# A change to a kernel

A Trainium2 kernel in raw Bass. Each change is traced through the code before it is run; then its result is given, and at the end why.

## The inputs

From the reference program:

~~~python
D_MODEL = 1024
BATCH = 1
SEQ = 256
DEPTH = 1
MIX_WIDTH = 256
CONV_K = 3
GMLP_GROUPS = 4
GMLP_CHUNK = 128
HEAD_DIM = 64
SB_HEADS = MIX_WIDTH // HEAD_DIM
FOX_HEADS = MIX_WIDTH // HEAD_DIM
Q_BLOCK = 128
N_BRANCH = 4
FFN_HIDDEN = -(-8 * D_MODEL // (3 * 256)) * 256
EPS = 1e-6
IN_SPLIT_SIZES = (MIX_WIDTH, MIX_WIDTH, MIX_WIDTH, 2 * MIX_WIDTH, MIX_WIDTH, MIX_WIDTH, MIX_WIDTH,
                  MIX_WIDTH, MIX_WIDTH, MIX_WIDTH, FOX_HEADS, N_BRANCH * D_MODEL)
N_IN = sum(IN_SPLIT_SIZES)
GRID_W = 64
CTX_LEN = 256
N_HEADS = 8
HEAD_DIM_2 = D_MODEL // 16
QK_W = N_HEADS * 2 * HEAD_DIM_2
V_W = N_HEADS * 2 * HEAD_DIM_2
ATTN_SCALE = HEAD_DIM_2 ** -0.5
ROT_FREQS = HEAD_DIM_2 // 4
ROPE_BASE = 10000.0
LAMBDA_STD = 0.1
F_GROUPS = 4
F_GROUP_DIM = D_MODEL // 8
F_W = F_GROUPS * F_GROUP_DIM
Q_OFF = 0
K_OFF = Q_OFF + QK_W
V_OFF = K_OFF + QK_W
F_OFF = V_OFF + V_W
GA_OFF = F_OFF + F_W
GF_OFF = GA_OFF + D_MODEL
PROJ_W = GF_OFF + D_MODEL
N_GROUPS = 4
def setup_inputs(seed=0):
    out = dict(first_inputs(seed))
    for name, value in second_inputs(seed + 1).items():
        if name != "x":
            out[name + "_2"] = value
    return out
def setup_inputs(seed=0):
    import zlib
    import numpy as np
    out = dict(_drawn_inputs(seed))
    spreads = {}
    factors = {'gmlp_ln_g': 5.027,
     'gmlp_ln_b': 8.0,
     'fox_q_norm_g': 7.164,
     'fox_k_norm_g': 6.886,
     'b_mod_2': 3.91,
     'norm1_g_2': 8.0,
     'norm2_g_2': 7.775,
     'lam_q1_2': 64.0,
     'lam_k1_2': 64.0,
     'lam_q2_2': 6.037,
     'lam_k2_2': 5.57,
     'subln_g_2': 8.0,
     'b_router_group_2': 8.0,
     'b_router_expert_2': 8.0,
     'final_g_2': 8.15}
    for name, (base, spread) in spreads.items():
        noise = np.random.default_rng([zlib.crc32(name.encode()), seed]).standard_normal(out[name].shape)
        drawn = base * np.exp(spread * noise) if base else spread * noise
        out[name] = __import__('jax').numpy.asarray(drawn.astype(out[name].dtype))
    for name, factor in factors.items():
        out[name] = (out[name] * factor).astype(out[name].dtype)
    return out
~~~

## The kernel

This version passes the check below. Parts that the changes do not touch are left out, as marked.

~~~python
from contextlib import ExitStack
import numpy as np
import concourse.bass as bass
from concourse import mybir
F32 = mybir.dt.float32
F32R = mybir.dt.float32r
ALU = mybir.AluOpType
ACT = mybir.ActivationFunctionType
AX = mybir.AxisListType
P = 128
D = 1024
SEQ = 256
KT = D // P
TT = SEQ // P
MIX = 256
FFN = 2816
FT_TILES = FFN // P
FFN_GROUPS = -(-FFN // 512)
# ... lines 19 to 30 left out
COL = 512
# ... lines 32 to 60 left out
    row = (tok // 64).astype(np.float32)
# ... lines 62 to 77 left out
    at, start = {}, 0
    for name, a in parts.items():
        at[name] = (start, a.shape[1])
# ... lines 81 to 83 left out
RESIDENT = TABLE_AT["slots"][0]
FIRST_TABLES = TABLE_AT["ones"][0]
ROWS = {}
for _name, _n in (("norm_mix_g", 8), ("norm_ffn_g", 8), ("norm1_g_2", 8), ("norm2_g_2", 8),
                  ("b_mod_2", 48), ("w_conv", 6), ("subln_g_2", 1)):
    ROWS[_name] = (sum(n for _, n in ROWS.values()), _n)
N_ROWS = sum(n for _, n in ROWS.values())
# ... lines 91 to 99 stand in the diff
        return w[:, start:start + n].rearrange("(k p) n -> p k n", p=P)
    w_in, w_ffn, w_in2, w_mod = a["w_in"][0], a["w_ffn_in"][0], a["w_in_2"][0], a["w_mod_2"]
    out = [("in", cols(w_in, s, min(COL, GATE_RAW - s))) for s in W_IN_STARTS]
    def features(kind, part, j):
        if part in (3, 4):
            own = w_mod[D * part + COL * (j // 4):D * part + COL * (j // 4 + 1), :].rearrange("(p k) n -> p k n", k=4)
            return "mod", own[:, j % 4:j % 4 + 2, :]
        return "mod", w_mod[D * part + P * j:D * part + P * (j + 2), :].rearrange("(k p) n -> p k n", p=P)
    mods = [features(*m) for m in MODS]
    def next_mods(n):
        return [mods.pop(0) for _ in range(n)]
    for i in range(8):
        out.append(("gate", cols(w_in, GATE_RAW + COL * i)))
        out += next_mods(GATE_MODS[i])
    wb = a["w_branch"][0].rearrange("n c d -> (n c) d")
    out += [("branch", cols(wb, COL * h)) for h in range(2)]
    out.append(("kc", cols(w_in2, K_OFF)))
    for h in range(2):
        out.append(("out1", cols(a["w_out"][0], COL * h)))
        out += next_mods(OUT1_MODS[h])
    out.append(("kc", cols(w_in2, K_OFF + COL)))
    wo = a["w_ffn_out"][0]
    def ffn(kind, i):
        n = min(COL, FFN - COL * i)
        if kind == "ffn_o":
            return kind, wo[COL * i:COL * i + n, :].rearrange("(k p) n -> p k n", p=P)
        return kind, cols(w_ffn, COL * i + (FFN if kind == "ffn_u" else 0), n)
# ... lines 127 to 143 stand in the diff
    out += [("out2_" + part, cols(a["w_out_2"][0, k:k + COL], COL * h)) for part, k, h in quarters]
    return out
def plan_late(a):
    gate, up, down = (a[f"w_exp_{n}_2"][0] for n in ("gate", "up", "down"))
    whole = {}
    for e in range(NEXP):
        whole["gate", e] = gate[e].rearrange("(h p k) n -> p h k n", p=P, k=4)
# ... lines 151 to 153 left out
    for e in range(NEXP + 1):
        if e < NEXP:
            order += [("gate", e, 0), ("up", e, 0), ("gate", e, 1), ("up", e, 1)]
# ... lines 157 to 159 left out
def plan_units(chunks):
    pieces, units, of_chunk = [], [], []
    for c, (name, src) in enumerate(chunks):
# ... lines 163 to 166 left out
        maker = None if not split else "dve" if name in ("in", "gate", "branch", "out1", "kc", "vc", "ffn_g", "ffn_u", "ffn_o", "ao_a", "ao_b", "out2_a", "out2_b") else "pool"
        of_chunk.append([])
        for k0 in range(0, ks, per_piece):
            kn = min(per_piece, ks - k0)
            pieces.append(dict(chunk=c, k0=k0, ks=kn, n=n, units=[]))
            for k in range(k0, k0 + kn, per_unit):
                pieces[-1]["units"].append(len(units))
                of_chunk[c].append(len(units))
                units.append(dict(piece=len(pieces) - 1, chunk=c, k0=k, ks=min(per_unit, k0 + kn - k), n=n, maker=maker))
    counts = dict(split=0, dve=0, pool=0, used=0)
    for u, unit in enumerate(units):
        if unit["maker"]:
# ... lines 179 to 182 left out
            if chunks[unit["chunk"]][0] in ("ao_a", "out2_a") or u != of_chunk[unit["chunk"]][-1] and chunks[unit["chunk"]][0] != "branch":
# ... lines 184 to 186 left out
def block_pair_kernel(nc, a, out):
    chunks = plan_chunks(a)
    pieces, units, units_of = plan_units(chunks)
    index = {}
    for i, (name, _) in enumerate(chunks):
        index.setdefault(name, []).append(i)
# ... lines 193 to 195 left out
    ctx = ExitStack()
    with ctx:
        def sb(name, shape, dt=F32):
            return ctx.enter_context(nc.sbuf_tensor(name, shape, dt))
        sems = {}
        def sem(name):
            if name not in sems:
                sems[name] = ctx.enter_context(nc.semaphore(name))
            return sems[name]
# ... lines 205 to 212 left out
        acts = sb("acts", [P, 10240], F32R)
        c_rows = nc.alloc_sbuf_tensor_at("c_rows", [P, 2, D], F32, offset=acts_base + 4 * 8192)
        late = nc.alloc_sbuf_tensor_at("late_ring", [P, 9 * SLOT], F32, offset=late_base)
        assert nc.sbuf_base >= late_base + 4 * 9 * SLOT
# ... lines 217 to 221 left out
        assert spent + TT * D <= TABLE_AT["rev"][0]
# ... lines 223 to 236 left out
        PG = ctx.enter_context(nc.psum_tensor("gemm_ps", [P, 4, 512], F32))
        PM = ctx.enter_context(nc.psum_tensor("mix_ps", [P, 4, 512], F32))
        def at(start, *dims):
            n = int(np.prod(dims))
            v = arena[:, start:start + n]
            if len(dims) == 1:
                return v
            names = "abcd"[:len(dims)]
            return v.rearrange(f"p ({' '.join(names)}) -> p {' '.join(names)}", **dict(zip(names, dims)))
# ... lines 246 to 273 left out
        lamv = at(18968, 4, HD)
        XN = at(11800, TT, D)
        JUNK = at(14872, D)
        TMP = at(14872, TT, COL)
        TF = at(0, KT, SEQ)
        SILU = at(9472, 2, 4, SEQ)
# ... lines 280 to 285 stand in the diff
        SG2 = at(10240, 2, TT, D)
        O = at(14336, TT, D)
        FN = at(14336, TT, COL)
        DT = at(15360, 2, 512)
        PP = at(16384, 2, 2, 512)
        RAW = at(16384, 2, 2, SEQ)
# ... lines 292 to 382 left out
        def after(u, n=3):
# ... lines 384 to 394 left out
        step = {}
        n_steps = 0
        for name, n in (("in", 6), ("gate", 8), ("branch", 8), ("kc0", 1), ("out1", 2), ("kc1", 1), ("ffn", 12), ("ctx2", 2), ("vc", 2), ("q", 2), ("k", 2), ("v", 2), ("f", 1), ("g2", 4),
# ... lines 398 to 405 left out
        made = [sem("pair0_made"), sem("pair1_made")]
        freed = [sem("pair0_freed"), sem("pair1_freed")]
        def pair_wait(eng, p, bank):
            eng.wait_ge(made[p % 2], 2 * (p // 2) + 1 + bank)
        def pair_free_wait(eng, p):
            if p >= 2:
# ... lines 412 to 417 stand in the diff
        FEATS_TURNED, WS_TURNED = PG[:, 2, 0:N_ROWS], PG[:, 3, :]
        DOWN, TURNED = PG[:, 2 * second_pair, :], PG[:, 2 * second_pair + 1, :]
        def down_bank(e):
            return DOWN if e < NEXP - 1 else up_bank(NEXP - 2)
        def gathered_to(g, q):
            return PM[:, q, :] if g == 0 else DOWN
# ... lines 424 to 427 left out
        TURN = {"x1": 0, "ctx": 1, "merged": 2, "x2": 3, "ctx2": 4, "x3": 5, "heads": 6, "y2": 7, "x4": 8}
        HIGH_BEFORE = {"x1": 0, "ctx": 1, "merged": 3, "x2": 5, "ctx2": 6, "x3": 7, "heads": 8, "y2": 10}
        def turned_to(name, k):
            if name == "ctx2":
                return bank(step["ctx2"] + k // 4, k % 4 // 2)[:, k % 2 * SEQ:(k % 2 + 1) * SEQ]
# ... lines 433 to 435 left out
        rows_ready, turned = sem("rows_ready"), sem("turned")
        cols_dve, cols_act = sem("cols_by_vector"), sem("cols_by_scalar")
        NORM = {"x1": 0, "ctx": 1, "x2": 2, "x3": 3, "last": 4}
        squares = sem("squares")
        ctx_root, x4_root = 5, 13
        block = ctx.enter_context(nc.Block())
        def last_product(i):
# ... lines 443 to 446 left out
            if name == "mod":
                return sem("mod_dots"), c + 1
            if name == "ffn_o":
                return sem("ffn_made"), c + 1
            steps = {"branch": step["branch"] + 4 * c + 3, "out1": step["out1"] + c, "kc": step["kc1" if c else "kc0"],
                     "fo": step["y"] + 1, "ao_b": step["y"] + 3 + c, "out2_b": step["out2"] + c}
            of = {"ffn_g": gate_step, "ffn_u": up_step}
            return of_step(of[name](c) if name in of else steps[name] if name in steps else step[name] + c)
        def unit_done(u):
# ... lines 456 to 458 left out
            if chunks[unit["chunk"]][0] == "branch":
                p = step["branch"] + 4 * index["branch"].index(unit["chunk"]) + unit["k0"] // 2
# ... lines 461 to 464 left out
        def whole_chunk(half, k=KT):
# ... lines 466 to 468 left out
        def _(sp):
# ... lines 470 to 487 left out
            def load_first(c):
# ... lines 489 to 498 left out
                elif c == index["out2_a"][1]:
# ... lines 500 to 502 left out
                    for p in (step["y"] + 3, step["y"] + 4):
                        sp.wait_ge(freed[p % 2], 2 * (p // 2 + 1))
                    load_late(1)
            for i, q in enumerate(pieces):
# ... lines 507 to 514 left out
                if units_of[q["chunk"]][-1] in q["units"]:
# ... lines 516 to 521 left out
            assert [units[u]["split"] % UNITS for u in units_of[index["out2_b"][0]]] == [2, 3]
# ... lines 523 to 533 left out
            with sp.If(again == 1):
                sp.wait_ge(late_used, len(late_order))
                for i in range(TT * NEXP):
# ... lines 537 to 539 left out
                    for h in range(2):
                        sp.dma_start(whole_chunk(0)[:, 4 * h:4 * h + 4, :], expert_weights["gate", e][:, h, :, :]).then_inc(sem("rest_in"), 16)
# ... lines 542 to 550 left out
        def _(pool):
# ... lines 552 to 587 left out
            def lo_up_to(u):
                while at_unit[0] <= u:
                    if units[at_unit[0]]["maker"] == "pool":
                        make_lo(pool, at_unit[0])
                    at_unit[0] += 1
            def end_of(name, c=-1):
                return units_of[index[name][c]][-1]
# ... lines 595 to 598 left out
            norm_roots("ctx")
            norm_roots("x2")
            norm_roots("x3")
            lo_up_to(units_of[index["g2"][3]][3])
            root(ds[:, 32:40])
            lo_up_to(end_of("fo"))
            root(ds[:, 40:48])
            def gate_diagonal(n):
                if n == 0:
                    pool.wait_ge(sem("scores"), HEADS2 * TT)
                    pool.wait_ge(sem("mod_dots"), len(MODS))
# ... lines 610 to 626 left out
            lo_up_to(len(units) - 1)
            norm_roots("last")
        @block.tensor
        def _(pe):
            mm = nc.tensor.matmul
            def turn(name, src, groups=range(4)):
                j = TURN[name]
                pe.wait_ge(rows_ready, TT * (j + 1))
# ... lines 635 to 640 left out
            def cols_ready(name):
                pe.wait_ge(cols_dve, 2 * TURN[name] + 1)
                second_half.append(2 * TURN[name] + 2)
            def product(c, outs, first=True, final=True, after_unit=()):
                for n, u in enumerate(units_of[c]):
# ... lines 646 to 648 left out
            def product_unit(u, outs, first, final):
# ... lines 650 to 656 left out
                at_end = u == units_of[unit["chunk"]][-1]
# ... lines 658 to 677 left out
            def rows(p, x_of, n=COL):
                return [(bank(p, t)[:, 0:n], "rows", x_of(t), slice(0, n), True, (made[p % 2], 1)) for t in range(TT)]
            def four_cols(p, r, tiles=4):
                return [(bank(p, m // 2)[:, m % 2 * SEQ:(m % 2 + 1) * SEQ], "cols", lambda h, k: place[:, r, h, k, :],
# ... lines 682 to 690 left out
            for t in range(TT):
                pe.wait_ge(rows_ready, t + 1)
                for k in range(KT):
                    last = nc.tensor.transpose(turned_to("x1", k)[:, t * P:(t + 1) * P], XN[:, t, k * P:(k + 1) * P], ident)
# ... lines 695 to 704 left out
            def half_rows(p, b, sel, inc=1):
                return [(bank(p, b)[:, t * MIX:(t + 1) * MIX], "rows", tokens(0, t), sel, t == 0, (made[p % 2], t * inc)) for t in range(TT)]
            def half_cols(p, b, start, inc=1):
                return [(bank(p, b)[:, m * SEQ:(m + 1) * SEQ], "cols", lambda h, k: place[:, 0, h, k, :],
# ... lines 709 to 793 left out
            for c in range(8):
                pair_free_wait(pe, step["gate"] + c)
                product(index["gate"][c], rows(step["gate"] + c, lambda t: tokens(0, t)))
                if c in between:
                    between[c]()
            for half in range(2):
                if half == 1:
                    turn("ctx", CTX)
                c = index["branch"][half]
                for u in units_of[c]:
                    unit = units[u]
                    n = unit["k0"] // 2
                    p = step["branch"] + 4 * half + n
# ... lines 807 to 811 left out
                    for t in range(TT):
                        for k in range(2):
                            xh, xl = (place[:, 1, h, 2 * n + k, t * P:(t + 1) * P] for h in range(2))
                            mm(bank(p, t), xh, hi[:, k, :], start=(k == 0), stop=False)
                            mm(bank(p, t), xh, lo[:, k, :], start=False, stop=False)
                            last = mm(bank(p, t), xl, hi[:, k, :], start=False, stop=(k == 1))
# ... lines 818 to 822 left out
            def turn_merged():
                pe.wait_ge(cols_dve, 2 * TURN["ctx"] + 2)
                turn("merged", XN)
            cols_ready("ctx")
# ... lines 827 to 832 left out
            kc(1, after_unit=[lambda: None, lambda: turn("x2", XN)])
# ... lines 834 to 840 left out
            for c in range(FFN_GROUPS):
                up(index["ffn_u"][c], up_step(c), 1)
                if c + 1 < FFN_GROUPS:
# ... lines 844 to 853 left out
                product(index["ffn_o"][c], outs, first=(c == 0), final=(c == FFN_GROUPS - 1))
            cols_ready("ctx2")
            for c in range(2):
                pair_free_wait(pe, step["vc"] + c)
                product(index["vc"][c], rows(step["vc"] + c, lambda t: tokens(1, t)), after_unit=[lambda: None, lambda: turn("x3", X3_ROWS)] if c == 1 else ())
# ... lines 859 to 917 left out
            fo_outs = [(bank(y0 + half, t), "rows", tokens(None, t, src=four), slice(half * COL, (half + 1) * COL), True,
                        (made[(y0 + half) % 2], 1)) for half in range(2) for t in range(TT)]
            def fo_unit(i):
                product_unit(units_of[index["fo"][0]][i], fo_outs, True, True)
# ... lines 922 to 924 left out
            for n in range(N + 2):
                if n < N:
# ... lines 927 to 930 left out
                    product_unit(units_of[index["g2"][c]][q], rows(p, lambda t: tokens(0, t)), True, True)
# ... lines 932 to 942 left out
            def gate_spread(n):
# ... lines 944 to 946 left out
                mm(bank(p, 1), ones, DIAG.rearrange("p k n -> p (k n)"), start=True, stop=True).then_inc(made[p % 2], 2)
# ... lines 948 to 1034 left out
            def gate_and_up(e, half):
# ... lines 1036 to 1038 left out
                for k in range(4 * half, 4 * half + 4):
                    fg, fu = late_at["gate", e, k // 4], late_at["up", e, k // 4]
# ... lines 1041 to 1154 left out
            with pe.If(again == 1):
                pe.wait_ge(sem("rest_rows"), 1)
                for k in range(KT):
                    for t in range(TT):
                        last = nc.tensor.transpose(PG[:, k // 2, k % 2 * SEQ + t * P:k % 2 * SEQ + (t + 1) * P], XN3[:, t, k * P:(k + 1) * P], ident)
                last.then_inc(sem("rest_x_turned"), 1)
                pe.wait_ge(sem("rest_x"), 1)
                for i in range(TT * NEXP):
# ... lines 1163 to 1165 left out
                    for b in range(2):
                        pe.wait_ge(sem("rest_in"), 96 * i + 64)
                        for k in range(KT):
                            last = mm(PG[:, b, :], REST_T[:, k, t * P:(t + 1) * P], whole_chunk(b)[:, k, :], start=(k == 0), stop=(k == KT - 1))
                    last.then_inc(sem("rest_up"), 1)
                    pe.wait_ge(sem("rest_hidden"), i + 1)
                    for k in range(4):
                        own = REST_HROW[:, k // 2 * SEQ:(k // 2 + 1) * SEQ].rearrange("q (p k) -> q k p", k=2)[:, k % 2, :]
                        last = nc.tensor.transpose(PG[:, 2, k * P:(k + 1) * P], own, ident)
# ... lines 1175 to 1177 left out
                    for half in range(2):
                        for k in range(4):
                            last = mm(PG[:, half, :], REST_HIDDEN[:, k, :], whole_down()[:, k, half * COL:(half + 1) * COL], start=(k == 0), stop=(k == 3))
                    last.then_inc(sem("rest_down"), 1)
        @block.scalar
        def _(act):
            A = nc.scalar.activation
            chain = [0]
            def link(ins):
                chain[0] += 1
                ins.then_inc(sem("act_chain"), 1)
                act.wait_ge(sem("act_chain"), chain[0])
            at_unit = [0]
            def hi_up_to(u):
                while at_unit[0] <= min(u, len(units) - 1):
                    if units[at_unit[0]]["maker"]:
                        make_hi(act, at_unit[0])
                    at_unit[0] += 1
            def hi_for(name, c=-1):
                hi_up_to(after(units_of[index[name][c]][-1]))
            def take(p, b, out, fn=ACT.Copy, src=None, **kw):
                pair_wait(act, p, b)
                A(out, bank(p, b) if src is None else src, fn, **kw).then_inc(freed[p % 2], 1)
# ... lines 1201 to 1205 left out
            def cols(name, r, full, scale=None, shift=None):
                j = TURN[name]
                for k in range(4, KT):
                    if k % 2 == 0:
                        act.wait_ge(turned, 4 * j + k // 2 + 1)
                    src = turned_to(name, k)
                    kw = {}
                    fn = ACT.Copy
                    if scale is not None:
                        kw["scale"] = scale(k)
                    if shift is not None:
                        kw["bias"] = shift(k)
                        fn = ACT.Identity
                    link(A(full[:, k, :], src, fn, **kw))
                if name == "ctx2":
                    act.nop().then_inc(freed[(step["ctx2"] + 1) % 2], 2)
                if r is None:
                    act.nop().then_inc(cols_act, 1)
                else:
                    A(place[:, r, 0, 4:KT, :], full[:, 4:KT, :], ACT.Copy).then_inc(cols_act, 1)
# ... lines 1226 to 1250 left out
            hi_up_to(1)
            act.wait_ge(sem("consts_read"), 1)
            cols("x1", 0, TF, scale=lambda k: feat("norm_mix_g", k))
            p = step["in"]
            hi_for("in", 0)
# ... lines 1256 to 1260 left out
            hi_for("in", 1)
            pair_wait(act, p + 1, 1)
            A(U, bank(p + 1, 1), ACT.Gelu_apprx_tanh).then_inc(freed[(p + 1) % 2], 1)
            hi_for("in", 2)
            pair_wait(act, p + 2, 0)
            A(V, bank(p + 2, 0), ACT.Gelu_apprx_tanh).then_inc(sem("v_gelu"), 1)
            act.wait_ge(sem("v_gelu"), 1)
            act.nop().then_inc(freed[(p + 2) % 2], 1)
            pair_wait(act, p + 2, 1)
            A(SQ, bank(p + 2, 1), ACT.Copy).then_inc(sem("stick_qk"), 1)
            act.wait_ge(sem("stick_qk"), 1)
            act.nop().then_inc(freed[(p + 2) % 2], 1)
            hi_for("in", 3)
            pair_wait(act, p + 3, 0)
            A(SK, bank(p + 3, 0), ACT.Copy).then_inc(sem("stick_qk"), 1)
            act.wait_ge(sem("stick_qk"), 2)
            act.nop().then_inc(freed[(p + 3) % 2], 1)
            pair_wait(act, p + 3, 1)
            A(SV, bank(p + 3, 1), ACT.Copy).then_inc(sem("stick_v"), 1)
            act.wait_ge(sem("stick_v"), 1)
            act.nop().then_inc(freed[(p + 3) % 2], 1)
            hi_for("in", 4)
            for t in range(TT):
                take(p + 4, t, FQK[:, t, :])
            hi_for("in", 5)
            for t in range(TT):
                pair_wait(act, p + 5, t)
                link(A(FV[:, t, :], bank(p + 5, t)[:, 0:MIX], ACT.Copy))
                A(FR[:, t, :], bank(p + 5, t)[:, MIX:MIX + 4], ACT.Copy).then_inc(freed[(p + 5) % 2], 1)
            def hi_to(c, n):
                hi_up_to(units_of[index["gate"][c]][n])
# ... lines 1292 to 1324 left out
            for c in range(8):
                hi_for("gate", c)
                for t in range(TT):
                    take(step["gate"] + c, t, sg(c, t), ACT.Sigmoid)
                for f in between.get(c, ()):
                    f()
            act.wait_ge(sem("ctx_in"), 16)
            norm_squares("ctx", CTX, JUNK_CTX)
            hi_up_to(units_of[index["branch"][1]][0])
            for t in range(TT):
# ... lines 1335 to 1345 stand in the diff
            hi_up_to(units_of[index["out1"][0]][0])
            def take_kc(c):
                p = step["kc1" if c else "kc0"]
                for b in range(2):
                    k = 4 * c + 2 * b
                    take(p, b, KTT[:, k:k + 2, 0:SEQ], src=bank(p, b).rearrange("p (j q) -> p j q", j=2))
            take_kc(0)
            hi_for("out1", 1)
            act.wait_ge(sem("x_1"), 4)
            norm_squares("x2", x, JUNK)
            hi_up_to(units_of[index["kc"][1]][-1])
            cols("x2", 1, TF, scale=lambda k: feat("norm_ffn_g", k))
            hi_for("kc", 1)
            take_kc(1)
            for c in range(6):
                p = gate_step(c)
                if c >= 2:
                    hi_for("ffn_o", c - 2)
                hi_for("ffn_g", c)
                if c >= 2:
                    act.wait_ge(sem("ffn_hidden"), c - 1)
                for b in range(2 if c < FFN_GROUPS - 1 else 1):
                    pair_wait(act, p, b)
                    A(SILU[:, c % 2, 2 * b:2 * b + 2, :], bank(p, b), ACT.Silu).then_inc(sem("silu_done"), 1)
                    act.wait_ge(sem("silu_done"), 2 * c + b + 1)
                    act.nop().then_inc(freed[p % 2], 1 if c < FFN_GROUPS - 1 else 2)
# ... lines 1372 to 1378 stand in the diff
            norm_squares("x3", x, JUNK2)
            def take_v(name, c, t0):
                p = step[name] + c
                for t in range(TT):
# ... lines 1383 to 1389 stand in the diff
            take_v("vc", 1, 0)
            for j in range(8):
                name, c = ("q", "k")[j // 4], j % 4 // 2
                p = step[name] + c
                hi_for(name, c)
                if j >= 2:
                    act.wait_ge(sem("rope_done"), j - 1)
                pair_wait(act, p, j % 2)
                A(RAW[:, j % 2, :, :], bank(p, j % 2), ACT.Copy).then_inc(sem("rope_raw"), 1)
                act.wait_ge(sem("rope_raw"), j + 1)
                act.nop().then_inc(freed[p % 2], 1)
            for c in range(2):
                hi_for("v", c)
                take_v("v", c, 2)
            act.wait_ge(freed[(step["v"] + 1) % 2], 2 * ((step["v"] + 1) // 2 + 1))
            act.nop().then_inc(sem("kv_ready"), 4)
            p = step["f"]
            hi_for("f")
            for t in range(TT):
                pair_wait(act, p, t)
                A(FN[:, t, :], bank(p, t), ACT.Copy).then_inc(sem("four_rows"), 1)
                act.wait_ge(sem("four_rows"), t + 1)
                act.nop().then_inc(freed[p % 2], 1)
# ... lines 1413 to 1415 left out
                    act.wait_ge(sem("four_2"), g - 1)
# ... lines 1417 to 1430 left out
            for n in range(N):
                hi_up_to(after(units_of[index["g2"][n // 4]][n % 4]))
# ... lines 1433 to 1453 left out
            hi_up_to(units_of[index["fo"][0]][-1])
# ... lines 1455 to 1457 left out
            hi_up_to(units_of[index["ao_a"][1]][-1])
            high_cols("heads", 0, 1, feat("subln_g_2"))
            hi_up_to(units_of[index["out2_a"][0]][-1])
            high_cols("y2", 1, 0, 0.5)
            hi_up_to(units_of[index["out2_a"][1]][-1])
            high_cols("y2", 1, 1, 0.5)
            hi_up_to(units_of[index["out2_b"][1]][-1])
# ... lines 1465 to 1507 left out
            with act.If(again == 1):
                for i in range(TT * NEXP):
                    act.wait_ge(sem("rest_up"), i + 1)
                    A(SL[:, 0, :], PG[:, 0, :], ACT.Silu).then_inc(sem("rest_silu"), 1)
# ... lines 1512 to 1518 left out
        def _(dve):
            V_ = nc.vector
            chain = [0]
            def link(ins):
                chain[0] += 1
                ins.then_inc(sem("vec_chain"), 1)
                dve.wait_ge(sem("vec_chain"), chain[0])
# ... lines 1526 to 1532 left out
            def norm_rows(name, src, dst, g_turn):
                j = NORM[name]
                for t in range(TT):
# ... lines 1536 to 1539 left out
                    if g_turn:
                        ins.then_inc(rows_ready, 1)
# ... lines 1542 to 1544 left out
            def lo_up_to(u):
                while at_unit[0] <= min(u, len(units) - 1):
                    if units[at_unit[0]]["maker"] == "dve":
                        make_lo(dve, at_unit[0])
                    at_unit[0] += 1
            def lo_for(name, c=-1):
                lo_up_to(after(units_of[index[name][c]][-1]))
# ... lines 1552 to 1554 left out
            def cols(name, r, full, scale=None, shift=None):
                first_cols(name, r, full, scale, shift)
                rest_cols(name, r, full)
# ... lines 1558 to 1560 left out
            def first_cols(name, r, full, scale=None, shift=None):
# ... lines 1562 to 1573 left out
                if name == "ctx2":
                    V_.nop().then_inc(freed[step["ctx2"] % 2], 2)
# ... lines 1576 to 1581 left out
            def half_low(name, r, full, half):
                own = slice(4 * half, 4 * half + 4)
                dve.wait_ge(cols_act, HIGH_BEFORE[name] + 1 + half)
                V_.tensor_tensor(place[:, r, 1, own, :], full[:, own, :], place[:, r, 0, own, :], ALU.subtract).then_inc(cols_dve, 1)
            mods_done = [0]
            def mod_dots(n):
                for i in range(mods_done[0], mods_done[0] + n):
                    kind, part, j0 = MODS[i]
                    piece = units[units_of[index["mod"][i]][0]]["piece"]
                    own = (0, 1, None, 2, 3, None)[part]
                    if i == 0:
                        dve.wait_ge(sem("c_rows"), 2)
                        dve.wait_ge(sem("small"), 16 * 12)
                    landed_wait(dve, piece)
                    for t in range(2):
                        j = j0 + t
                        w = raw(piece)[:, t, :]
                        bias = late_feats[:, part - 3, j:j + 1] if part in (3, 4) else feat("b_mod_2", KT * part + j)
                        dst = gate_cols[:, part // 3, j:j + 1] if kind == "gate" else modT[:, own, j, 1:2] if kind == "ctx" else modT[:, own, j, 0:1]
                        ins = V_.tensor_tensor_reduce(w, w, c_rows[:, 1 if kind == "ctx" else 0, :], 1.0, bias, ALU.mult, ALU.add, dst)
                    ins.then_inc(sem("mod_dots"), 1)
                    if kind != "gate" and part in (1, 4) and j0 == KT - 2:
                        dve.wait_ge(sem("mod_dots"), i + 1)
                        g = late_feats[:, 2, :] if part == 4 else feats("norm1_g_2", 0, 8)
                        v = modT[:, own, :, 1 if kind == "ctx" else 0]
                        V_.scalar_tensor_tensor(v, v, 1.0, g, ALU.add, ALU.mult).then_inc(sem("mod_cols"), 1)
                mods_done[0] += n
            dve.wait_ge(sem("x_in"), 16)
            dve.wait_ge(sem("last_x_and_tables_in"), 32)
            norm_rows("x1", x, XN, True)
            dve.wait_ge(sem("consts_turned"), 1)
            V_.tensor_copy(feat_cols[:, :], FEATS_TURNED).then_inc(sem("consts_read"), 1)
            lo_up_to(0)
            dve.wait_ge(sem("consts_read"), 1)
            cols("x1", 0, TF, scale=lambda k: feat("norm_mix_g", k))
            lo_up_to(1)
# ... lines 1618 to 1620 left out
            lo_up_to(units_of[1][-1])
            def lo_to(name, c, n):
                lo_up_to(units_of[index[name][c]][n])
            lo_to("in", 2, 2)
            p = step["in"]
            pair_wait(dve, p + 1, 0)
            dve.wait_ge(sem("exponent_and_pad"), 2)
            dve.wait_ge(freed[p % 2], 2)
            V_.tensor_tensor(XC[:, :, 2:SEQ + 2], CC, bank(p + 1, 0).rearrange("p (j q) -> p j q", j=2), ALU.mult).then_inc(freed[(p + 1) % 2], 1)
            dve.wait_ge(freed[(p + 1) % 2], 2)
            for j in range(2):
# ... lines 1632 to 1635 left out
                if j == 0:
                    lo_to("in", 2, 3)
            link(V_.tensor_tensor(CC, CC, CB, ALU.mult))
            split(place[:, 1, 0, 0:2, :], place[:, 1, 1, 0:2, :], CC, "branch_T")
            lo_to("in", 3, 2)
# ... lines 1641 to 1647 left out
            sq = TMP[:, :, 0:MIX]
            link(V_.tensor_tensor(sq, V, V, ALU.mult))
            link(V_.tensor_reduce(var, sq, AX.X, ALU.add))
            inv_sqrt(V_.tensor_scalar(var, var, 1.0 / MIX, EPS, ALU.mult, ALU.add), lambda: lo_to("in", 3, 3))
# ... lines 1652 to 1654 left out
            lo_to("in", 5, 2)
            dve.wait_ge(freed[(p + 4) % 2], 2 * ((p + 4) // 2 + 1))
            nh = 2 * HEADS1
            heads = FQK.rearrange("p t (h d) -> p t h d", d=HD)
            sq4 = TMP
# ... lines 1660 to 1662 left out
            inv_sqrt(V_.tensor_scalar(r, r, 1.0 / HD, EPS, ALU.mult, ALU.add), lambda: lo_to("gate", 0, 0))
            link(V_.tensor_scalar(r[:, :, 0:HEADS1], r[:, :, 0:HEADS1], HD ** -0.5, None, ALU.mult))
            link(V_.tensor_tensor(heads, heads, r.unsqueeze(3).to_broadcast([P, TT, nh, HD]), ALU.mult))
            lo_to("gate", 0, 1)
# ... lines 1667 to 1674 left out
            dve.wait_ge(freed[(p + 5) % 2], 2 * ((p + 5) // 2 + 1))
# ... lines 1676 to 1679 left out
            lo_to("gate", 1, 2)
            mod_dots(1)
# ... lines 1682 to 1685 left out
            lo_to("gate", 2, 1)
            mod_dots(1)
            dve.wait_ge(sem("stick_ln"), 1)
            link(V_.tensor_tensor(T3, T3, T2, ALU.add))
            dve.wait_ge(sem("more_tables"), 16)
            V_.tensor_tensor(T3, T3, tab("strict").unsqueeze(1).to_broadcast([P, 4, 384]), ALU.mult).then_inc(sem("stick_l"), 1)
            lo_to("gate", 2, 2)
            link(V_.tensor_tensor(T1, T1, tab("strict_neg").unsqueeze(1).to_broadcast([P, 4, 384]), ALU.add))
            lo_to("gate", 2, 3)
# ... lines 1695 to 1707 stand in the diff
            m4 = PM[:, 1, :].rearrange("p (j t n) -> p j t n", j=2, t=TT)
            mixed = XC[:, :, 0:SEQ]
            y4 = mixed.rearrange("p j (t n) -> p j t n", t=TT)
            for j in range(2):
                ins = V_.tensor_tensor(y4[:, j], m4[:, j], bs[:, j, :].unsqueeze(1).to_broadcast([P, TT, P]), ALU.add)
                if j == 0:
# ... lines 1714 to 1724 left out
            lo_to("gate", 5, 3)
            mod_dots(2)
            lo_to("gate", 6, 3)
            mod_dots(2)
# ... lines 1729 to 1741 left out
            lo_to("gate", 7, 2)
            dve.wait_ge(sem("fox_p_turned"), 1)
            V_.tensor_copy(T3, PM[:, :, 0:384]).then_inc(sem("fox_pT"), 1)
            lo_to("gate", 7, 3)
            mod_dots(1)
            lo_to("branch", 0, 2)
            dve.wait_ge(sem("fox_o"), 1)
            split(place[:, 1, 0, 6:8, :], place[:, 1, 1, 6:8, :], o, "branch_T")
            for half in range(2):
                for n in range(4):
                    p = step["branch"] + 4 * half + n
                    lo_to(*[("branch", 0, 3), ("branch", 1, 0), ("branch", 1, 1), ("branch", 1, 2), ("branch", 1, 3), ("kc", 0, 0),
                            ("kc", 0, 1), ("kc", 0, 2)][4 * half + n])
                    if (half, n) == (0, 1):
                        for t_ in range(TT):
                            j = 2 * NORM["ctx"] + t_
                            dve.wait_ge(squares, j + 1)
# ... lines 1759 to 1784 stand in the diff
            lo_to("out1", 0, 2)
            def add_out1(half):
                p = step["out1"] + half
                for t in range(TT):
                    pair_wait(dve, p, t)
                    xs = x[:, t, half * COL:(half + 1) * COL]
                    V_.tensor_tensor(xs, xs, bank(p, t), ALU.add).then_inc(sem("x_1"), 1)
# ... lines 1792 to 1802 stand in the diff
            lo_to("kc", 1, 3)
            dve.wait_ge(rows_ready, TT * (TURN["x2"] + 1))
            V_.nop().then_inc(rows_ready, TT)
            cols("x2", 1, TF, scale=lambda k: feat("norm_ffn_g", k))
            def hidden(p, buf, dst, tiles, done):
                for b in range(tiles // 2):
                    pair_wait(dve, p, b)
                    V_.tensor_tensor(buf[:, 2 * b:2 * b + 2, :], buf[:, 2 * b:2 * b + 2, :],
                                     bank(p, b).rearrange("p (j q) -> p j q", j=2), ALU.mult).then_inc(freed[p % 2], 1 if tiles == 4 else 2)
                dve.wait_ge(freed[p % 2], 2 * (p // 2 + 1))
                split(dst[:, 0, 0:tiles, :], dst[:, 1, 0:tiles, :], buf[:, 0:tiles, :], done)
            for c in range(FFN_GROUPS):
                if c == 3:
                    dve.wait_ge(sem("small2"), 16 * 6)
                    for j in range(2):
                        link(V_.tensor_tensor(lamv[:, 2 * j, :], lamv[:, 2 * j, :], lamv[:, 2 * j + 1, :], ALU.mult))
# ... lines 1819 to 1847 stand in the diff
            lam = ds[:, 5:6]
            link(V_.tensor_scalar(lam, ds[:, 4:5], 0.2, None, ALU.add))
            link(V_.tensor_scalar(feat("subln_g_2"), feat("subln_g_2"), 0.8, None, ALU.mult))
# ... lines 1851 to 1858 stand in the diff
                dve.wait_ge(sem("rope_rot"), j + 1)
                link(V_.tensor_tensor(rot, PM[:, j % 2, :].rearrange("p (a q) -> p a q", a=2),
                                      tab("sin").unsqueeze(1).to_broadcast([P, 2, SEQ]), ALU.mult))
                link(V_.tensor_tensor(dst, straight, tab("cos").unsqueeze(1).to_broadcast([P, 2, SEQ]), ALU.mult))
# ... lines 1863 to 1868 stand in the diff
            N = HEADS2 * TT
            heads_root = [0]
            def lo_of(name, half):
                lo_up_to(units_of[index[name][half]][-1])
            def heads_var(half):
                r = ds[:, 32 + 8 * half:40 + 8 * half]
# ... lines 1875 to 1909 left out
            for half in range(2):
                p = step["y"] + half
                for t in range(TT):
                    pair_wait(dve, p, t)
                    g = SG2[:, 1, t, half * COL:(half + 1) * COL]
                    V_.scalar_tensor_tensor(Y[:, t, half * COL:(half + 1) * COL], g, 1.0, bank(p, t), ALU.add, ALU.mult).then_inc(freed[p % 2], 1)
            def take_gate(p, c, dst):
                pair_wait(dve, p, 1)
                V_.tensor_copy(dst[:, c * COL:(c + 1) * COL], bank(p, 1)).then_inc(freed[p % 2], 2)
                dve.wait_ge(freed[p % 2], 2 * (p // 2) + 2)
# ... lines 1920 to 1924 left out
            for half in range(2):
                p = step["y"] + 3 + half
                for t in range(TT):
                    pair_wait(dve, p, t)
                    g = SG2[:, 0, t, half * COL:(half + 1) * COL]
                    tmp = XN3[:, t, 0:COL]
                    V_.scalar_tensor_tensor(tmp, g, 1.0, bank(p, t), ALU.add, ALU.mult).then_inc(freed[p % 2], 1)
                if half == 1:
                    lo_of("out2_a", 0)
                for t in range(TT):
                    dve.wait_ge(freed[p % 2], 2 * (p // 2) + t + 1)
                    ys = Y[:, t, half * COL:(half + 1) * COL]
                    V_.tensor_tensor(ys, ys, XN3[:, t, 0:COL], ALU.add).then_inc(sem("y_rows"), 1)
                if half == 0:
                    lo_up_to(units_of[index["out2_a"][0]][0])
# ... lines 1940 to 1949 left out
            for half in range(2):
                p = step["out2"] + half
                for t in range(TT):
                    pair_wait(dve, p, t)
                    xs = x[:, t, half * COL:(half + 1) * COL]
                    tmp = XN3[:, t, half * COL:(half + 1) * COL]
                    V_.tensor_tensor(tmp, G1[:, half * COL:(half + 1) * COL], bank(p, t), ALU.mult).then_inc(freed[p % 2], 1)
                    dve.wait_ge(freed[p % 2], 2 * (p // 2) + t + 1)
                    V_.tensor_tensor(xs, xs, tmp, ALU.add).then_inc(sem("x_3"), 1)
# ... lines 1959 to 1969 left out
            assert roots[0] == x4_root
# ... lines 1971 to 1982 left out
            def first_max(src, top, hot, tmp, order):
# ... lines 1984 to 1987 left out
                link(V_.tensor_reduce(tmp, hot, AX.X, ALU.max))
                link(V_.tensor_tensor(hot, hot, spread(tmp, n), ALU.is_equal))
# ... lines 1990 to 2105 left out
            with dve.If(again == 1):
# ... lines 2107 to 2118 left out
                for k in range(KT):
                    ins = V_.tensor_scalar(REST_T[:, k, :], PG[:, k // 2, k % 2 * SEQ:(k % 2 + 1) * SEQ], modT[:, 3, k, 0:1], modT[:, 2, k, 0:1],
                                           ALU.mult, ALU.add)
                ins.then_inc(sem("rest_x"), 1)
                for i in range(TT * NEXP):
                    t, e = i // NEXP, i % NEXP
                    dve.wait_ge(sem("rest_silu"), i + 1)
                    V_.tensor_tensor(REST_HROW, SL[:, 0, :], PG[:, 1, :], ALU.mult).then_inc(sem("rest_hidden"), 1)
                    dve.wait_ge(sem("rest_turned"), i + 1)
                    V_.tensor_copy(REST_HIDDEN, PG[:, 2, :].rearrange("p (k q) -> p k q", k=4)).then_inc(sem("rest_hidden_T"), 1)
                    dve.wait_ge(sem("rest_down"), i + 1)
                    gate = late_gates[:, t, e:e + 1]
                    for half in range(2):
                        acc = REST_ACC[:, half * COL:(half + 1) * COL]
                        if e == 0:
                            ins = V_.tensor_scalar(acc, PG[:, half, :], gate, None, ALU.mult)
                        else:
                            ins = V_.scalar_tensor_tensor(acc, PG[:, half, :], gate, acc, ALU.mult, ALU.add)
# ... lines 2137 to 2171 left out
~~~

## The check

Each version is built for the chip and then run in the instruction-level simulator with its race detector on. The run must end, and the outputs must be finite and agree with the reference within bounds. A version can fail by a data race, a semaphore race, a deadlock, NaN or inf, wrong values, a read of memory that it has not written, or a refusal by the build. The simulator fills memory that was never written with NaN and refuses most reads of bytes that still belong to an earlier tile.

## Change 1, to the kernel above

~~~diff
--- before.py
+++ after.py
@@ -91,9 +91,10 @@
 MODS = [("ctx", part, j) for part in (0, 1) for j in range(0, KT, 2)]
 MODS += [("c", part, j) for part in (0, 1, 3, 4) for j in range(0, KT, 2)]
 MODS += [("gate", part, j) for part in (2, 5) for j in range(0, KT, 2)]
-GATE_MODS = (1, 1, 2, 2, 2, 2, 2, 1)
-OUT1_MODS = (2, 2)
-FFN_GATE_MODS = 3
+GATE_MODS = (1, 1, 0, 1, 2, 2, 2, 1)
+OUT1_MODS = (1, 0)
+FFN_MODS = (5, 5, 4)
+LAST_MODS = 7
 SYNC_ROWS = [n for n in ROWS if n not in ("w_conv", "subln_g_2")]
 def plan_chunks(a):
     def cols(w, start, n=COL):
@@ -127,17 +128,19 @@
     out.append(ffn("ffn_g", 0))
     for i in range(FFN_GROUPS):
         out.append(ffn("ffn_u", i))
-        out += next_mods(1)
+        out += next_mods(i < FFN_MODS[0])
         if i + 1 < FFN_GROUPS:
             out.append(ffn("ffn_g", i + 1))
-        if i < FFN_GATE_MODS:
-            out += next_mods(1)
+        out += next_mods(i < FFN_MODS[1])
         out.append(ffn("ffn_o", i))
-        out += next_mods(1)
-    assert not mods
+        out += next_mods(i < FFN_MODS[2])
     out += [("vc", cols(w_in2, V_OFF + COL * i)) for i in range(2)]
     for name, start, n in (("q", Q_OFF, 2), ("k", K_OFF, 2), ("v", V_OFF, 2), ("f", F_OFF, 1), ("g2", GA_OFF, 4)):
-        out += [(name, cols(w_in2, start + COL * i)) for i in range(n)]
+        for i in range(n):
+            out.append((name, cols(w_in2, start + COL * i)))
+            if name in ("q", "k", "v", "f"):
+                out += next_mods(1)
+    assert not mods
     out.append(("fo", a["w_four_out_2"][0].rearrange("(k p) n -> p k n", p=P)))
     quarters = [("a", 0, 0), ("a", 0, 1), ("b", COL, 0), ("b", COL, 1)]
     out += [("ao_" + part, cols(a["w_attn_out_2"][0, k:k + COL], COL * h)) for part, k, h in quarters]
@@ -280,6 +283,8 @@
         TF_C, TF_C2 = at(8200, KT, SEQ), at(16384, KT, SEQ)
         def sg(c, t):
             return at(c * 1024 + t * COL if c < 6 else (17944, 16408)[c - 6] + t * COL, COL)
+        def both_gates(c):
+            return at(c * 1024 if c < 6 else (17944, 16408)[c - 6], TT, COL)
         QT = at(0, KT, SEQ)
         KTT = at(2048, KT, 2 * SEQ)
         V2 = at(6144, 4, D)
@@ -412,6 +417,8 @@
                 eng.wait_ge(freed[p % 2], 2 * (p // 2))
         def bank(p, b):
             return PG[:, 2 * (p % 2) + b, :]
+        def both_banks(p):
+            return PG[:, 2 * (p % 2):2 * (p % 2) + 2, :]
         first_pair, second_pair = step["mod_g2"] % 2, (step["mod_g2"] + 1) % 2
         def up_bank(e):
             return PG[:, 2 * first_pair + e % 2, :]
@@ -1335,11 +1342,11 @@
                 j = 2 * NORM["ctx"] + t
                 act.wait_ge(sem("root_ready"), ctx_root + t)
                 A(CTX[:, t, :], CTX[:, t, :], ACT.Copy, scale=rs[:, j:j + 1]).then_inc(rows_ready, 1)
-            hi_up_to(units_of[index["branch"][1]][1])
+            hi_up_to(units_of[index["branch"][1]][2])
             act.wait_ge(sem("mod_cols"), 1)
             for half in range(2):
                 half_cols("ctx", 0, TF_C, half, lambda k: modT[:, 1, k, 1:2], lambda k: modT[:, 0, k, 1:2])
-                hi_up_to(units_of[index["branch"][1]][2 + half])
+                hi_up_to(units_of[index["branch"][1]][3])
             hi_up_to(units_of[index["kc"][0]][2])
             high_cols("merged", 1, 0)
             high_cols("merged", 1, 1)
@@ -1372,7 +1379,7 @@
             hi_for("ffn_o", 4)
             hi_up_to(units_of[index["vc"][0]][1])
             cols("ctx2", 1, TF_C2, scale=lambda k: modT[:, 1, k, 1:2], shift=lambda k: modT[:, 0, k, 1:2])
-            hi_for("ffn_o")
+            hi_up_to(units_of[index["vc"][1]][0])
             act.wait_ge(sem("lam_sums"), 2)
             A(ds[:, 2:4], ds[:, 0:2], ACT.Exp).then_inc(sem("lam_exp"), 1)
             act.wait_ge(sem("x_2"), 4)
@@ -1383,7 +1390,7 @@
                     take(p, t, V2[:, t0 + t, c * COL:(c + 1) * COL])
             hi_for("vc", 0)
             take_v("vc", 0, 0)
-            hi_up_to(units_of[index["vc"][1]][-1])
+            hi_up_to(units_of[index["q"][0]][1])
             act.wait_ge(sem("mod_cols"), 2)
             cols("x3", 0, TF, scale=lambda k: modT[:, 1, k, 0:1], shift=lambda k: modT[:, 0, k, 0:1])
             hi_for("vc", 1)
@@ -1695,13 +1702,13 @@
             dve.wait_ge(sem("fox_ln"), 1)
             link(V_.tensor_tensor(fs[:, 0:8], fs[:, 0:8], fs[:, 8:16], ALU.subtract))
             V_.tensor_copy(NLF.rearrange("p t h n -> p (t h) n"), fs[:, 0:8].unsqueeze(2).to_broadcast([P, 8, P])).then_inc(sem("fox_f"), 1)
-            mod_dots(2)
             lo_to("gate", 3, 3)
-            mod_dots(2)
+            mod_dots(1)
             lo_to("gate", 4, 3)
-            mod_dots(2)
+            mod_dots(1)
             dve.wait_ge(sem("stick_c"), 1)
             V_.tensor_tensor(T1, T1, PM[:, :, 0:384], ALU.subtract).then_inc(sem("stick_logw"), 1)
+            mod_dots(1)
             lo_to("gate", 5, 2)
             dve.wait_ge(sem("spatial_mix"), 1)
             dve.wait_ge(freed[(p + 1) % 2], 2)
@@ -1759,26 +1766,24 @@
                             roots[0] += 1
                             V_.tensor_scalar(rs[:, j:j + 1], ss[:, j:j + 1], 1.0 / D, EPS, ALU.mult, ALU.add).then_inc(sem("var_ready"), 1)
                         assert roots[0] == ctx_root + 1
-                    if half == 1 and n >= 2:
-                        half_low("ctx", 0, TF_C, n - 2)
-                    for t in range(TT):
-                        pair_wait(dve, p, t)
-                        if (half, n, t) == (0, 0, 0):
-                            dve.wait_ge(freed[(step["gate"] + 7) % 2], 2 * ((step["gate"] + 7) // 2 + 1))
-                            dve.wait_ge(freed[(step["gate"] + 6) % 2], 2 * ((step["gate"] + 6) // 2 + 1))
-                        g = sg(2 * n + half, t)
-                        m = XN[:, t, half * COL:(half + 1) * COL]
-                        if n == 0:
-                            V_.tensor_tensor(m, g, bank(p, t), ALU.mult).then_inc(freed[p % 2], 1)
+                    pair_wait(dve, p, 1)
+                    if (half, n) == (0, 0):
+                        dve.wait_ge(freed[(step["gate"] + 7) % 2], 2 * ((step["gate"] + 7) // 2 + 1))
+                        dve.wait_ge(freed[(step["gate"] + 6) % 2], 2 * ((step["gate"] + 6) // 2 + 1))
+                    g = both_gates(2 * n + half)
+                    m = XN[:, :, half * COL:(half + 1) * COL]
+                    if n == 0:
+                        V_.tensor_tensor(m, g, both_banks(p), ALU.mult).then_inc(freed[p % 2], 2)
+                    else:
+                        V_.tensor_tensor(TMP, g, both_banks(p), ALU.mult).then_inc(freed[p % 2], 2)
+                        dve.wait_ge(freed[p % 2], 2 * (p // 2) + 2)
+                        ins = V_.tensor_tensor(m, m, TMP, ALU.add)
+                        if half == 1 and n == 3:
+                            ins.then_inc(rows_ready, TT)
                         else:
-                            tmp = TMP[:, t, :]
-                            V_.tensor_tensor(tmp, g, bank(p, t), ALU.mult).then_inc(freed[p % 2], 1)
-                            dve.wait_ge(freed[p % 2], 2 * (p // 2) + t + 1)
-                            ins = V_.tensor_tensor(m, m, tmp, ALU.add)
-                            if half == 1 and n == 3:
-                                ins.then_inc(rows_ready, 1)
-                            else:
-                                link(ins)
+                            link(ins)
+                    if half == 1 and n in (1, 2):
+                        half_low("ctx", 0, TF_C, n - 1)
             lo_to("kc", 0, 3)
             low_cols("merged", 1, 0, 1.0)
             low_cols("merged", 1, 1, 1.0)
@@ -1792,11 +1797,10 @@
                     dve.wait_ge(sem("x_1"), 2 * half + t + 1)
                     V_.nop().then_inc(freed[p % 2], 1)
             lo_to("out1", 0, 3)
-            mod_dots(2)
+            mod_dots(1)
             lo_to("out1", 1, 1)
             add_out1(0)
             lo_to("out1", 1, 3)
-            mod_dots(2)
             lo_to("kc", 1, 2)
             add_out1(1)
             norm_rows("x2", x, XN, True)
@@ -1819,29 +1823,29 @@
                         V_.tensor_reduce(ds[:, j:j + 1], lamv[:, 2 * j, :], AX.X, ALU.add).then_inc(sem("lam_sums"), 1)
                 if c >= 1:
                     lo_to("ffn_o", c - 1, -1)
-                    mod_dots(1)
+                    mod_dots(c - 1 < FFN_MODS[2])
                 lo_to("ffn_u", c, -1)
-                mod_dots(1)
-                lo_for("ffn_u", c)
+                mod_dots(c < FFN_MODS[0])
+                if c < FFN_GROUPS - 1:
+                    lo_for("ffn_u", c)
                 dve.wait_ge(sem("silu_done"), 2 * c + (2 if c < FFN_GROUPS - 1 else 1))
                 if c >= 2:
                     dve.wait_ge(sem("ffn_made"), c - 1)
                 hidden(up_step(c), SILU[:, c % 2], hidden_at(0)[:, c % 2],
                        4 if c < FFN_GROUPS - 1 else 2, "ffn_hidden")
-                if c < FFN_GATE_MODS:
+                if c < FFN_MODS[1]:
                     lo_to("ffn_g", c + 1, -1)
                     mod_dots(1)
-            lo_to("ffn_o", FFN_GROUPS - 1, -1)
-            mod_dots(1)
             lo_up_to(units_of[index["vc"][0]][1])
             cols("ctx2", 1, TF_C2, scale=lambda k: modT[:, 1, k, 1:2], shift=lambda k: modT[:, 0, k, 1:2])
-            lo_up_to(units_of[index["vc"][0]][2])
+            lo_up_to(units_of[index["vc"][0]][3])
             dve.wait_ge(sem("ffn_made"), FFN_GROUPS)
             for t in range(TT):
                 for half in range(2):
                     xs = x[:, t, half * COL:(half + 1) * COL]
                     V_.tensor_tensor(xs, xs, PM[:, 2 * t + half, :], ALU.add).then_inc(sem("x_2"), 1)
             dve.wait_ge(sem("x_2"), 4)
+            lo_up_to(units_of[index["vc"][1]][0])
             norm_rows("x3", x, X3_ROWS, True)
             dve.wait_ge(sem("lam_exp"), 1)
             link(V_.tensor_tensor(ds[:, 4:5], ds[:, 2:3], ds[:, 3:4], ALU.subtract))
@@ -1851,8 +1855,9 @@
             lo_up_to(units_of[index["vc"][1]][-1])
             dve.wait_ge(sem("mod_cols"), 2)
             cols("x3", 0, TF, scale=lambda k: modT[:, 1, k, 0:1], shift=lambda k: modT[:, 0, k, 0:1])
-            assert mods_done[0] == len(MODS)
             for j in range(8):
+                if j in (0, 2, 4, 6):
+                    mod_dots(1)
                 dst = QT[:, 2 * j:2 * j + 2, :] if j < 4 else KTT[:, 2 * (j - 4):2 * (j - 4) + 2, SEQ:2 * SEQ]
                 straight, rot = RAW[:, j % 2, :, :], ROT[:, j % 2, :, :]
                 dve.wait_ge(sem("rope_raw"), j + 1)
@@ -1863,6 +1868,9 @@
                 V_.tensor_tensor(dst, dst, rot, ALU.add).then_inc(sem("rope_done"), 1)
                 dve.wait_ge(sem("rope_done"), j + 1)
             V_.nop().then_inc(sem("kv_ready"), 4)
+            mod_dots(3)
+            assert mods_done[0] == len(MODS)
+            dve.wait_ge(sem("mod_dots"), len(MODS))
             for g in range(4):
                 dve.wait_ge(sem("four_2"), g + 1)
                 split(four[:, 0, g, :], four[:, 1, g, :], PM[:, 2 + g % 2, 0:SEQ], "four_B")
~~~

### Trace

1. Hunks in diff order.
 - Constants: `GATE_MODS`, `OUT1_MODS`, new `FFN_MODS`, `LAST_MODS`.
 - `plan_chunks`: the "mod" chunks move, seven of them behind q, k, v and f.
 - `both_gates(c)`: arena view [P,2,512]. `both_banks(p)`: PG view of two banks.
 - Scalar, branch/ctx: highs up to branch1[2] earlier, branch1[3] after the first half.
 - Scalar, after ctx2: highs to vc1[0]. Before the x3 columns: highs to q0[1].
 - Vector, gate phase: `mod_dots` counts.
 - Vector, branch: one op over both banks, `freed` +2, `rows_ready` +TT, `half_low` moved.
 - Vector, out1, FFN, vc, rope: `mod_dots` and `lo_up_to` placement. A wait on all dots comes before `four`.

2. Does the plan empty `mods`? `MODS` has 8+16+8 = 32 entries. GATE_MODS sums to 1+1+0+1+2+2+2+1 = 10, and OUT1 to 1. The FFN terms are `i < FFN_MODS[..]`: 5+5+4 = 14. q, k, v, f give 2+2+2+1 = 7. The total is 32, so `assert not mods` holds. `next_mods(True)` uses `range(True)`, which Python accepts. `LAST_MODS` is never read in the printed lines.

3. Does Vector run 32 dots? Gate phase: 1 (gate1), 1 (gate2), 1 (after gate3), 1 (after gate4), 1 (after stick_c), 2, 2, 1 = 10. Out1: 1, making 11. FFN: `c < 5` gives 5, `c < FFN_MODS[1]` gives 5, `c - 1 < 4` for c=1..5 gives 4, making 25. Rope: j=0,2,4,6 gives 4, then 3, making 32. `assert mods_done[0] == len(MODS)` passes.

4. Are the dots in stream order with the lows that Vector makes? Gate stream: g0 m0 g1 m1 g2 g3 m2 g4 m3 m4 g5 m5 m6 g6 m7 m8 g7 m9. Vector does m2 after `lo_to("gate", 3, 3)`, m3 after gate4[3], m4 before gate5[2], m5 and m6 after gate5[3]. None of these dots runs ahead of a low that it would block. FFN first trip: u0 m11 g1 m12 o0 m13. Vector: lows of u0, a dot, the look-ahead lows of g1, hidden, the last low of g1, a dot; next trip lows of o0, a dot. Trip c=4: u4, dot, g5, dot. Trip c=5: o4 with `False` = 0 dots, u5 with 0 dots. Everything matches.

5. Are the modulation columns in time? Index 7 (ctx, part 1, j 6) triggers the first `mod_cols`. It is done after gate6, before the branch phase, and Scalar waits `mod_cols` 1 there. Index 15 (c, part 1, j 6) comes in the FFN, since 11 to 24 run there, ahead of `wait_ge(sem("mod_cols"), 2)`. Index 23 also falls in the FFN. Only gate entries 25 to 31 are late, and the printed reader, the Pool's `gate_diagonal`, waits `mod_dots` for len(MODS).

6. Do the late dots read live inputs? `c_rows` lies at `acts_base + 4 * 8192`, the last 2048 columns of `acts`. `four` has the shape 2x4x256 = 2048, and its base is not printed; it may be those bytes. Vector writes `four` by `split(four[:, 0, g, :]...)` only after the new `dve.wait_ge(sem("mod_dots"), len(MODS))`, which orders all reads of `c_rows` first. Other writers of that tail, if any, stand in left-out lines.

7. Can the late dots deadlock with the raw ring? The stream is q0 m25 q1 m26 k0 m27 k1 m28 v0 m29 v1 m30 f m31. The makers of q, k, v, f are Scalar for highs and Pool for lows. At j=0 Scalar does `hi_for("q", 0)`, looking three units ahead into q1, beyond m25. Vector runs m25 before its wait on `rope_raw` 1, so the slot is released without Scalar. At j=2 Scalar may reach k0 beyond m26; Vector reaches m26 once `rope_raw` 2, which Scalar gave at j=1, and `rope_rot` 2 have come. For v0's look-ahead past m29, Vector needs `rope_raw` 8, already given, and `rope_rot` 8. The nop for `kv_ready` precedes `mod_dots(3)`, so Vector's share of `kv_ready` is not held by m29 to m31. These land as Scalar and Pool release k1 and v, for which no printed wait needs Vector's later `four` work. The cycle does not form.

8. Branch views: `sg(c, t)` is base + t*512; `at(base, TT, COL)` gives [P,2,512] with the same addresses. c=6 ends at 17944+1024 = 18968, the start of `lamv`. For p even `both_banks` is PG[:,0:2,:], for p odd PG[:,2:4,:], equal to `bank(p,0)` and `bank(p,1)`. XN[:, :, half] is [P,2,512], TMP is [P,2,512]. There is one PSUM input, fp32. Is a two-bank read legal? The Trainium skill's "Advanced Engine Details and Errata" says that one instruction may read several PSUM banks on this chip.

9. Branch ordering. `pair_wait(dve, p, 1)` waits made >= 2(p//2)+2. Bank 0's matmuls were issued earlier, and matmuls complete in program order (skill page "TensorE: Matmul & The Clock Gate"). The other pair is being written by the PE in other banks. The op adds 2 to `freed`, the total that the PE expects. n=1: the multiply into TMP, a wait freed >= 2(p//2)+2, then the add. The n=0 product in XN finished before the later multiply that was waited for, Vector being in order. n=2 writes TMP after `link` of the n=1 add. n=3, half 1: rows_ready goes up by 2, from 4 to 6 = TT*(2+1) for "merged". The ctx rows came before, since `half_low` waits on their columns.

10. `half_low` now ends trips n=1 and n=2 of half 1, waiting cols_act 2 and 3. Could Scalar be stuck before them? Scalar: highs to branch1[2], `mod_cols`, half 0, high branch1[3], half 1, then kc0. The ring size UNITS is not printed; taking 4, its tightest likely value, branch1[2] needs pair branch0[2] made, which needs Vector's n=0 release only. branch1[3] needs branch0[3] made, needing Vector's n=1 release. Vector at half 0, n=1 needs low branch1[0], whose high is already made. The turn of ctx stands before the PE's half 1 and needs no high of branch1 after branch1[0]. At half 1, n=1 Vector asks for low kc0[0]: its high needs branch1[0] made, released by half 0, n=2. kc0[2] at n=3 needs branch1[2] made, released by half 1, n=0. All are satisfied in order.

11. FFN end. For c=5 the look-ahead `lo_for` goes; `lo_to("ffn_u", 5, -1)` still gives the PE its lows. The removed `lo_to("ffn_o", 5, -1)` is covered by `lo_up_to(vc0[1])`, since the walk includes every earlier unit. vc0[3] follows `cols("ctx2")`, and Scalar makes those highs straight after its own ctx2 columns, before its wait on `x_2`. Vector then wants low vc1[0] before the x3 norm: high vc1[0] needs vc0[0] used; the PE needs only ctx2's columns and low vc0[0], both present.

12. Scalar's highs to q0[1] before the x3 columns. With four slots q0[1] needs vc1[1] used. The PE's `after_unit=[lambda: None, lambda: turn("x3", X3_ROWS)]` turns x3 after vc1[1], so that unit needs no x3 column. Its low comes from Vector before `cols("x3")`. Asking for q0[2] there would be the dangerous index; q0[1] stops short of it.

13. Weighing: counts, views and semaphore totals agree, and no printed cycle or race appears. The riskiest new access is the late read of `c_rows` beside writes of `four`, closed by `dve.wait_ge(sem("mod_dots"), len(MODS))`. The remaining risk is in unprinted lines: ring sizes, the table loads and other users of the acts tail. The forecast is a pass.

Verdict before the run: it passes the check (chance of passing: 82 in 100).

### Result

The version passed the check. It also gave the right result on a Trainium2 chip.

## Why change 1 passed

A near version failed with a data race:

~~~text
RaceCondition: Single-core race (core 0)
WRITE(acts) without proper synchronization with prior op READ(c_rows_49) which is DVE instruction #470, but this WRITE is only synchronized with DVE instructions through #467.
Prior Instruction I-10244 : DVE TENSOR_TENSOR_REDUCE out=[dt.float32@ring_set+1024:[[8192, 128], [1, 1024]], dt.float32@gate_cols_set+15:[[16, 128], [1, 1]]] in=[dt.float32@ring_set+1024:[[8192, 128], [1, 1024]], dt.float32@c_rows_49_set:[[2048, 128], [1, 1024]], dt.float32@feat_cols_set+79:[[87, 128], [1, 1]], 1] isa_opcode=174 verify=True op_name=TENSOR_TENSOR_REDUCE rd1_en=True subdim=0 shape=CustomDveShape.TTSS imm2=0.0 row=1 perf_max=0 stateful=False 
[cut]
~~~

From that version to this one:

~~~diff
--- before.py
+++ after.py
@@ -1871,4 +1871,5 @@
             mod_dots(3)
             assert mods_done[0] == len(MODS)
+            dve.wait_ge(sem("mod_dots"), len(MODS))
             for g in range(4):
                 dve.wait_ge(sem("four_2"), g + 1)
~~~

The easiest place to break was the reuse of the `c_rows` bytes. `c_rows` is placed at `acts_base + 4 * 8192`, so it covers the last 2048 columns of `acts`. Every entry of `MODS` that `mod_dots` handles reads it, and this change moves the last seven entries into and after the rope loop, in five calls that stand before `split(four[:, 0, g, :], four[:, 1, g, :], ...)`.

The line that keeps it right is `dve.wait_ge(sem("mod_dots"), len(MODS))`. The last instruction of each entry increments `mod_dots`, so the count of 32 means that every read has completed.

The near version lacks only that wait. Its message names DVE instruction #470, a `TENSOR_TENSOR_REDUCE` reading `c_rows_49` with destination `gate_cols_set+15`. That is `gate_cols[:, 1, 7:8]`, the second dot of the last `MODS` entry. A later write to `acts` was ordered only through #467. The writer's name is cut; a write of `four`, by Scalar or Vector, is likely.

The deciding rule, that a write over bytes an earlier Vector instruction reads needs proper synchronization reaching that read's completion, comes from the message. Adding the wait removed the report. What the near version does on a chip is not run.

The trace in hindsight. The forecast was right. Step 6 decided it: it tied the late reads of `c_rows` to the writes of `four` and to the new wait. The near version supports that overlap, since its write is into `acts`.

Step 6 left the base of `four` open, and step 10 guessed "taking 4" for the ring size. Steps 7 and 12 also rested on unprinted ring sizes and left-out lines. The pass settles for the simulator, and the chip run for its result, that no deadlock forms.

Step 9 is true but incomplete where it says "n=2 writes TMP after `link` of the n=1 add". The order is half 0 then half 1, each over n, and the sentence holds within each half. One omitted case, half 1's n=1 after half 0's n=3, is also linked.

Step 12's warning that q0[2] would be the dangerous index has no support in the printed lines. With four slots it needs vc1[2] used, whose product reads `tokens(1, t)`, not the x3 columns, and whose low Vector also makes before `cols("x3", ...)`.

To carry over. When reads of a buffer are moved later and its bytes are shared under another name, check that a completion wait covering the last moved read stands before the first write through the other name.
